# A change to a kernel

A Trainium2 kernel in Tile. Each change is traced through the code before it is run; then its result is given, and at the end why.

## The inputs

From the reference program:

~~~python
D_MODEL = 1024
BATCH = 1
SEQ = 1024
DEPTH = 1
CTX_LEN = 256
GRID_W = 64
W_LRU = 1024
LRU_HEADS = 16
LRU_HEAD_DIM = W_LRU // LRU_HEADS
CONV_W = 4
LRU_C = 8.0
W_FFT = 512
FFT_GROUPS = 4
FFT_GROUP_DIM = W_FFT // FFT_GROUPS
W_POOL = 512
POOL_WINDOWS = (2, 4, 8, 16)
POOL_GROUPS = len(POOL_WINDOWS)
POOL_GROUP_DIM = W_POOL // POOL_GROUPS
N_BRANCH = 3
IN_COLS = 2 * W_LRU + 2 * W_FFT + 2 * W_POOL + N_BRANCH * D_MODEL
SPLIT_POINTS = tuple(int(v) for v in np.cumsum([W_LRU, W_LRU, W_FFT, W_FFT, W_POOL, W_POOL]))
RMS_EPS = 1e-6
POS_BASE = 10000.0
kernel_name = "hybrid_rglru_fourier_pool_dit"
_first_inputs = setup_inputs
_narrow_inputs = setup_inputs
~~~

The reference program's inputs, by name, type and shape:

~~~text
x: float32 [1, 1024, 1024]
c: float32 [1, 1024]
ctx: float32 [1, 256, 1024]
c_ctx: float32 [1024]
norm_g: float32 [1, 1024]
ada_w: float32 [1, 1024, 3072]
ada_b: float32 [1, 3072]
w_in: float32 [1, 1024, 7168]
conv_w: float32 [1, 4, 1024]
conv_b: float32 [1, 1024]
lru_wa: float32 [1, 2, 16, 64, 64]
lru_ba: float32 [1, 2, 1024]
lru_wx: float32 [1, 2, 16, 64, 64]
lru_bx: float32 [1, 2, 1024]
lru_lam: float32 [1, 2, 1024]
fft_w: float32 [1, 4, 128, 128]
pool_w: float32 [1, 4, 128, 128]
pool_scale: float32 [1, 512]
proj_a: float32 [1, 1024, 1024]
proj_b: float32 [1, 512, 1024]
proj_c: float32 [1, 512, 1024]
w_out: float32 [1, 1024, 1024]
final_g: float32 [1024]
~~~

## The kernel

This version passes the check below. Parts that the changes do not touch are left out, as marked.

~~~python
from contextlib import ExitStack
import concourse.bass as bass
import concourse.tile as tile
from concourse import mybir
from concourse._compat import with_exitstack
F32 = mybir.dt.float32
F32R = mybir.dt.float32r
AF = mybir.ActivationFunctionType
ALU = mybir.AluOpType
D = 1024
T = 1024
TC = 256
NK = 8
HALF = 512
EPS = 1e-6
WINS = (2, 4, 8, 16)
O_NG, O_AB, O_CW, O_CB, O_BA, O_BX, O_LAM, O_PS = 0, 8, 32, 64, 72, 88, 104, 120
N_SMALL = 124
B_ULRU, B_ZLRU, B_UF, B_ZF, B_UP, B_ZP, B_G = 0, 8, 16, 20, 24, 28, 32
@with_exitstack
def tile_hybrid_mixer(
# ... lines 22 to 41 left out
    k_row: bass.AP,
    k_col: bass.AP,
    out: bass.AP,
    dbg=None,
):
# ... lines 47 to 69 stand in the diff
        return pacc.tile([128, 1024], F32, tag="acc", name=name)
# ... lines 71 to 79 stand in the diff
    def f(t):
        return t.bitcast(F32)
    def act(o, i, func=AF.Identity, **kw):
        S.activation(out=o, in_=i, func=func, **kw)
    def tt(o, a, b, op):
        V.tensor_tensor(o, a, b, op=op)
    def stt(o, a, s, b, op0, op1, **kw):
        V.scalar_tensor_tensor(o, a, s, b, op0=op0, op1=op1, **kw)
    def dump(name, ap):
        if dbg is not None and name in dbg:
            SP.dma_start(out=dbg[name], in_=ap)
    def split(hi, lo, src, eng="act", low="dve"):
        if eng == "act":
            S.copy(hi, src)
        elif eng == "pool":
            G.tensor_scalar(hi, src, 1.0, 0.0, op0=ALU.mult, op1=ALU.add)
        else:
            V.tensor_copy(hi, src)
        (G if low == "pool" else V).tensor_tensor(lo, src, f(hi), op=ALU.subtract)
    class Weight:
# ... lines 100 to 107 left out
        def low(self, eng):
            eng.tensor_tensor(self.lo, self.raw, f(self.hi), op=ALU.subtract)
            self.raw = None
        def ready(self, eng="act", low="dve"):
            if self.raw is not None:
                self.mk()
                split(self.hi, self.lo, self.raw, eng, low)
                self.raw = None
            return self
    class Queue:
# ... lines 118 to 120 left out
        def load(self, n):
            while len(self.made) < min(n, len(self.items)):
                key, src, shape, two = self.items[len(self.made)]
                self.made.append((key, Weight(key, src, shape, two)))
        def start(self):
            self.load(self.AHEAD)
        def get(self, key):
            for k, w in self.made:
                if k == key:
                    return w
            raise KeyError(key)
        def take(self, key, eng="act", ahead=1, low="dve"):
            assert self.items[self.pos][0] == key, (key, self.items[self.pos][0])
            self.load(self.pos + 1 + max(self.AHEAD, ahead))
            w = self.made[self.pos][1].ready(eng, low)
            for n in range(ahead):
                if self.pos + 1 + n < len(self.made):
                    self.made[self.pos + 1 + n][1].ready(eng, low)
            self.made[self.pos] = (key, None)
            self.pos += 1
            return w
    def mm3(o, pairs, first=True, last=True):
        n = len(pairs)
        for i, (wh, wl, xh, xl) in enumerate(pairs):
            PE.matmul(out=o, lhsT=wl, rhs=xh, start=first and i == 0, stop=False)
            PE.matmul(out=o, lhsT=wh, rhs=xl, start=False, stop=False)
            PE.matmul(out=o, lhsT=wh, rhs=xh, start=False, stop=last and i == n - 1)
    sml = const.tile([128, N_SMALL], F32, name="sml")
# ... lines 149 to 157 left out
    c8 = sc[:, 48:64]
    c4 = sc[:, 64:80]
    tmp = [sc[:, 80 + 16 * i:96 + 16 * i] for i in range(4)]
    rss = sc[:, 144:160]
    ht = {}
    ch = [None] * 2
    cl = [None] * 2
    def hs(k, h):
        return ht[k, h][:, 0:HALF], ht[k, h][:, HALF:T]
    def proj_half(o, w, h, ks=range(NK), **kw):
        mm3(o[:, h * HALF:(h + 1) * HALF],
            [(w.hi[:, k, :], w.lo[:, k, :]) + hs(k, h) for k in ks], **kw)
# ... lines 170 to 172 left out
    def item(key):
# ... lines 174 to 177 left out
        n = int(key[-1])
        if key[:-1] == "bd":
            return key, bdw[n], (128, 4, 128), True
        if key[:-1] == "pa":
            return key, pa[n], KK, False
# ... lines 183 to 190 stand in the diff
    with tc.manual_schedule():
        later = []
        def flush():
            todo = later[:]
            later.clear()
            for t in todo:
                t()
# ... lines 198 to 201 left out
        act(rss[:, 0:1], eps, AF.Exp)
        SP.dma_start(out=sml, in_=small)
        SP.dma_start(out=edge, in_=k_edge)
        SP.dma_start(out=pos, in_=k_pos)
        xt = [f4(f"x{k}") for k in range(NK)]
# ... lines 207 to 215 stand in the diff
        SP.dma_start(out=sb[0], in_=cc[0:1, :].to_broadcast([128, 1024]))
        load_ada(0)
        wt["u0"] = Weight("wu0", in_block(B_ULRU))
        load_ada(1)
        wt["z0"] = Weight("wz0", in_block(B_ZLRU))
        load_ada(2)
# ... lines 222 to 228 stand in the diff
            v = xt[k][:, h0 * HALF:h1 * HALF].rearrange("p (r c) -> p r c", c=64)
            m = (h1 - h0) * n
            if k < 4:
                e = pos[:, k * 16 + h0 * n:k * 16 + h1 * n].unsqueeze(2).to_broadcast([128, m, 64])
# ... lines 233 to 241 stand in the diff
        def warm_up(n):
            for _ in range(n):
                PE.matmul(out=pre_ps[:, 0:512], lhsT=warm[:, 0:128], rhs=warm, start=True, stop=True)
        def rstd_part(vs, pss):
            for v, ps in zip(vs, pss):
                act(v, ps, AF.Ln, scale=1.0 / D, bias=eps)
            for v in vs:
                act(v, v, AF.Exp, scale=-0.5)
        def dot_v(t, v, dst):
# ... lines 251 to 264 left out
        def xr(k, sl, eng):
            eng.tensor_tensor(xt[k][:, sl], xt[k][:, sl], rstd[:, sl], op=ALU.mult)
        def h_hi(k):
            sc_, sh_ = gsc[0][:, k:k + 1], shc[0][:, k:k + 1]
            for h in range(2):
                act(hs(k, h)[0], xt[k][:, H[h]], bias=sh_, scale=sc_)
            for h in range(2):
                act(xt[k][:, H[h]], xt[k][:, H[h]], bias=sh_, scale=sc_)
        def h_lo(k, eng):
            for h in range(2):
                hi, lo = hs(k, h)
                eng.tensor_tensor(lo, xt[k][:, H[h]], f(hi), op=ALU.subtract)
        def wave(k, names):
            for n in range(3):
# ... lines 279 to 286 stand in the diff
        def ctx_dot(m, eng):
            k, is_sh = m // 2, m % 2
            eng(ada_t.pop(k if is_sh else 8 + k), 1, (shc if is_sh else gsc)[1][:, k:k + 1])
        lam = sml[:, O_LAM:O_LAM + 16]
        t0, t1, t2, t3 = tmp
# ... lines 292 to 310 left out
        ps = [sm("ss0"), sm("ss1")]
# ... lines 312 to 333 left out
        V.tensor_copy(wt["u0"].mk(), wt["u0"].raw)
# ... lines 335 to 344 left out
        fix(1, 0)
        xr(1, FULL, V)
        xr(2, FULL, G)
        wt["z1"].ready("pool", "pool")
# ... lines 349 to 355 stand in the diff
        mod(2)
        h_lo(1, V)
        wave(1, ("u0", "z0"))
# ... lines 359 to 370 stand in the diff
            new_h(k)
            h_hi(k)
            if k < NK - 1:
                mod(k + 1)
# ... lines 375 to 394 left out
        psc = sm("ssc")
        rc = rstd[:, 0:TC]
        sq = junkg[0]
        def ctx_square():
            for i in range(2):
                act(junkg[i], cx[i].rearrange("p k t -> p (k t)"), AF.Square)
            G.tensor_tensor(sq, sq, junkg[1], op=ALU.add)
            for n in (2 * TC, TC):
                G.tensor_tensor(sq[:, 0:n], sq[:, 0:n], sq[:, n:2 * n], op=ALU.add)
        def ctx_sum():
            PE.matmul(out=psc[:, 0:TC], lhsT=ones, rhs=sq[:, 0:TC], start=True, stop=True)
        def ctx_scale(k):
            fix(k, 1)
            v = cx[k // 4][:, k % 4, :]
            stt(v, v, gsc[1][:, k:k + 1], rc, ALU.mult, ALU.mult)
            act(ch[k // 4][:, k % 4, :], v, bias=shc[1][:, k:k + 1])
        def ctx_low(k):
            v = cx[k // 4][:, k % 4, :]
            stt(cl[k // 4][:, k % 4, :], v, shc[1][:, k:k + 1], f(ch[k // 4])[:, k % 4, :], ALU.add, ALU.subtract)
        A = {}
        def preload(func):
            act(rss[:, 0:1], eps, func)
        def U(j, eng="pool", low="dve"):
            w = wt[f"u{j}"] = queue.take(f"u{j}", eng, 2, low)
            pacc_t[f"u{j}"] = acc(f"u{j}")
            for h in range(2):
                proj_half(pacc_t[f"u{j}"], w, h)
        def C(j):
            w = wt.pop(f"u{j}")
            o = pacc_t[f"c{j}"] = sm(f"c{j}")
            mm3(o[:, 0:TC], [(w.hi[:, k, :], w.lo[:, k, :], ch[k // 4][:, k % 4, :], cl[k // 4][:, k % 4, :])
                             for k in range(NK)])
        def Z(j, eng="pool"):
            w = queue.take(f"z{j}", eng)
            pacc_t[f"z{j}"] = acc(f"z{j}")
# ... lines 430 to 566 stand in the diff
            stt(t, t, 1.0, sbg, ALU.mult, ALU.mult, accum_out=gtc[:, d:d + 1])
            tt(gtc[:, d:d + 1], gtc[:, d:d + 1], sml[:, O_AB + 16 + d:O_AB + 17 + d], ALU.add)
        ops = {}
# ... lines 570 to 581 stand in the diff
            tt(a, c, a, ALU.subtract)
            tt(c, c, b, ALU.subtract)
            tt(d, d, c, ALU.subtract)
        def op_split(kk, eng="dve", low="pool"):
            for nm, src in zip(("T3", "T1", "T2", "T4"), quarters.pop(kk)):
# ... lines 587 to 622 stand in the diff
            def prep(self, i):
                x11, x12 = (self.raw[0][:, sl] for sl in H)
                x21, x22 = (self.raw[1][:, sl] for sl in H)
                if i == 0:
# ... lines 627 to 635 left out
                elif i == 4:
                    src = x12
                    G.tensor_tensor(src, src, self.s, op=ALU.subtract)
                elif i == 5:
                    src = x21
# ... lines 641 to 650 stand in the diff
                     for kk in range(4)])
            def evac(self, i):
                ps = self.ps.pop(i)[:, 0:HALF]
                if i < 2:
                    t = self.t[i] = f2(f"c{self.n}_{i}")
# ... lines 656 to 703 stand in the diff
                V.tensor_copy(u[:, 512:513], ue[:, 256:257])
                keep(f"UF{g}", u)
            return [sums, differences, cosines, sines]
        def pool(g, u):
            w = WINS[g]
            hw = w // 2
            st = [u]
# ... lines 711 to 719 stand in the diff
                return go
            def tail():
                cur = st[-1]
                sf = p1.tile([128, 16], F32, tag="t1", name=f"sf{g}")
# ... lines 724 to 731 left out
                if hw > 1:
                    ro = 15 + sum(x // 2 - 1 for x in WINS[:g])
                    tt(q[:, T - hw + 1:T], sf[:, 1:hw], edge[:, ro:ro + hw - 1], ALU.mult)
                    tt(q[:, T - hw + 1:T], q[:, T - hw + 1:T], u[:, T - hw + 1:T], ALU.subtract)
# ... lines 736 to 750 stand in the diff
                pairs.append(Pair(len(pairs), *todo[len(pairs)]))
            return pairs[n]
        def prep_to(n):
            nonlocal done
# ... lines 755 to 784 stand in the diff
        def y_split(j):
            yh[j], yl[j] = r4(f"yh{j}"), r4(f"yl{j}")
            split(yh[j], yl[j], yf[j])
# ... lines 788 to 803 stand in the diff
                if i == 0:
                    queue2.start()
                if i == 3:
                    queue2.get("pa0").ready()
                for j in ((0,), (1, 2), (3,), (4,), (5,))[i - 2] if i > 1 else ():
                    y_split(j)
# ... lines 810 to 823 stand in the diff
                    mm3(o[:, H[h]], [(w.hi[:, k, :], w.lo[:, k, :], yh[k][:, H[h]], yl[k][:, H[h]]) for k in ks],
                        first=0 in ks, last=NK - 1 in ks)
            flush()
            tt(g, g, o, ALU.mult)
        tabs = {}
        TW = (774, 1024, 512)
        def load_tabs():
            off = 0
            for n, wd in enumerate(TW):
                lo = f4(f"tf{n}", (128, wd))
                SP.dma_start(out=lo, in_=k_tab[:, off:off + wd])
                tabs[n] = lo
                off += wd
# ... lines 837 to 843 stand in the diff
                n, sl = 0, slice(b * 258, (b + 1) * 258)
            elif cls < 3:
                n, sl = 1, slice((cls - 1) * 512 + b * 256, (cls - 1) * 512 + (b + 1) * 256)
            else:
                n, sl = 2, slice(b * 256, (b + 1) * 256)
# ... lines 849 to 855 left out
        def group_dft():
            cg, fw = pq["cg"], pq["fw"]
            pq["h"], pq["l"] = [], []
            for n in range(2):
                ps = sm(f"pq{n}")
                PE.matmul(out=ps, lhsT=cg[:, n * 128:(n + 1) * 128], rhs=fw, start=True, stop=True)
                hi, lo = r2(f"pqh{n}"), r2(f"pql{n}")
# ... lines 863 to 866 left out
        def load_fold(g):
            w = fetch(f"UF{g}", f4(f"fo{g}"))
            fh, fl = r4(f"fh{g}"), r4(f"fl{g}")
            ex = p1.tile([128, 2, 128], F32R, tag="t1", name=f"ex{g}")
# ... lines 871 to 875 left out
        def S1(g):
            fh, fl, ex = ff.pop(("f", g))
            o, o2 = acc(f"s1_{g}"), sm(f"s1e_{g}")
            for b in range(8):
                n = b // 4
                ph, pl = pq["h"][n][:, g * 128:(g + 1) * 128], pq["l"][n][:, g * 128:(g + 1) * 128]
                sl = slice(b * 128, (b + 1) * 128)
# ... lines 883 to 885 left out
            ah, al = r4(f"ah{g}"), r4(f"al{g}")
            split(ah, al, o)
            xe = p1.tile([128, 2, 128], F32R, tag="t1", name=f"xe{g}")
            split(xe[:, 0, :], xe[:, 1, :], o2[:, 0:128])
# ... lines 890 to 902 stand in the diff
                    prs.append((ah[:, sl], al[:, sl]) + table(cls, b))
                if cls == 0:
# ... lines 905 to 913 stand in the diff
            cv = c[:, 0:512].rearrange("p (k e) -> p k e", e=2)
            tt(cv, cv, sv, ALU.add)
            z = fetch(f"ZF{g}", f4(f"zf{g}"))
            tt(y[:, 0:512], y[:, 0:512], z[:, 0:512], ALU.mult)
# ... lines 918 to 920 left out
        def load_poolw():
            raw = f4("pwf", (128, 512))
# ... lines 923 to 925 left out
        def load_pool(g):
# ... lines 927 to 929 left out
        def MP(g):
            ph, pl = ff.pop(("p", g))
            o = acc(f"mp{g}")
            sl = slice(g * 128, (g + 1) * 128)
# ... lines 934 to 944 left out
        group_dft()
        split_tabs()
        load_poolw()
        load_fold(0)
        def run(keys):
# ... lines 950 to 956 stand in the diff
                sl = slice(h * HALF, (h + 1) * HALF)
                mm3(o[:, sl], [(w.hi[:, g0 + g, :], w.lo[:, g0 + g, :], ys[g][0][:, sl],
                                ys[g][1][:, sl]) for g in range(4)])
        gtb = f4("gtb")
# ... lines 961 to 964 left out
        def gate_row(h):
            ps = sm(f"gt{h}")
            PE.matmul(out=ps, lhsT=ones, rhs=diag[h].rearrange("p d c -> p (d c)"), start=True, stop=True)
            S.copy(gtb[:, H[h]], ps)
        ident = p1.tile([128, 128], F32, tag="t1", name="ident")
        SP.dma_start(out=ident, in_=k_mat[:, 128:256])
# ... lines 971 to 997 left out
                gate_row(d - 4)
            if d > 4:
                load_wo(d - 5)
        mh, ml = [None] * 8, [None] * 8
# ... lines 1002 to 1008 stand in the diff
            woh[k], wol[k] = r4(f"woh{k}"), r4(f"wol{k}")
            split(woh[k], wol[k], raw, "act", "pool")
        for d in range(8):
            if d < 6:
# ... lines 1013 to 1022 left out
            g2, m = gates.pop((2, d)), macc[d]
            tt(g2, g2, o, ALU.mult)
            tt(m, m, g2, ALU.add)
        msplit(7)
        dump("m2", f(ml[7]))
        fgt = f4("fgt")
        SP.dma_start(out=fgt, in_=fg.to_broadcast([128, 1024]))
        colt = f2("colt")
# ... lines 1031 to 1037 stand in the diff
                SP.dma_start(out=er[r * 64:(r + 1) * 64, :],
                             in_=k_row[2 * i + r:2 * i + r + 1, :].to_broadcast([64, 512]))
            G.tensor_tensor(xp[i][:, 0:512], xp[i][:, 0:512], er, op=ALU.add)
            G.tensor_tensor(xp[i][:, 512:1024], xp[i][:, 512:1024], colt, op=ALU.add)
        for i in range(3):
            load_res(i)
        po = {}
        def WO(i, ks, first, last):
            if first:
                po[i] = acc(f"o{i}")
            for h in range(2):
                sl = slice(h * HALF, (h + 1) * HALF)
                mm3(po[i][:, sl], [(mh[k][:, i * 128:(i + 1) * 128], ml[k][:, i * 128:(i + 1) * 128],
                                    woh[k][:, sl], wol[k][:, sl]) for k in ks], first=first, last=last)
        def finish(i):
# ... lines 1053 to 1056 left out
            for h in range(2):
                sl = slice(h * HALF, (h + 1) * HALF)
# ... lines 1059 to 1064 left out
            for h in range(2):
                sl = slice(h * HALF, (h + 1) * HALF)
# ... lines 1067 to 1122 left out
    th = lambda k: 2 * np.pi * ((t * k[None, :]) % 1024) / 1024
    ke, ko = 2 * np.arange(256), 2 * np.arange(256) + 1
    ke0 = 2 * np.arange(258)
    ce = np.cos(th(ke0))
# ... lines 1127 to 1129 left out
    co, se, so = np.cos(th(ko)), np.sin(th(ke)), np.sin(th(ko))
# ... lines 1131 to 1144 left out
    bd = np.zeros((8, 128, 4, 128), np.float32)
# ... lines 1146 to 1171 left out
def kernel(**inputs):
# ... lines 1173 to 1176 left out
    for name, a in zip(_NAMES, _layout(inputs)):
        arrays[f"in_{name}"] = a
        args.append(nc.dram_tensor(f"in_{name}", a.shape, mybir.dt.from_np(a.dtype), kind="ExternalInput").ap())
    args.append(nc.dram_tensor("out", (T, D), F32, kind="ExternalOutput").ap())
# ... lines 1181 to 1184 left out
~~~

## The check

Each version is built for the chip and then run in the instruction-level simulator with its race detector on. The run must end, and the outputs must be finite and agree with the reference within bounds. A version can fail by a data race, a semaphore race, a deadlock, NaN or inf, wrong values, a read of memory that it has not written, or a refusal by the build. The simulator fills memory that was never written with NaN and refuses most reads of bytes that still belong to an earlier tile. Tile gives a tile its slot at its first write; tiles of one tag take their slots in the order in which the code first writes them, while other ready work may be reordered; a deadlock over slots is found when the kernel is built.

## Change 1, to the kernel above

~~~diff
--- before.py
+++ after.py
@@ -47,23 +47,18 @@
     nc = tc.nc
     V, S, G, PE, SP = nc.vector, nc.scalar, nc.gpsimd, nc.tensor, nc.sync
     const = ctx.enter_context(tc.tile_pool(name="const", bufs=1))
-    p4 = ctx.enter_context(tc.tile_pool(name="p4", bufs=37))
-    p5 = ctx.enter_context(tc.tile_pool(name="p5", bufs=9))
-    p2 = ctx.enter_context(tc.tile_pool(name="p2", bufs=4))
+    p4 = ctx.enter_context(tc.tile_pool(name="p4", bufs=46))
+    p2 = ctx.enter_context(tc.tile_pool(name="p2", bufs=8))
     p1 = ctx.enter_context(tc.tile_pool(name="p1", bufs=3))
-    pacc = ctx.enter_context(tc.tile_pool(name="pacc", bufs=3, space=bass.MemoryType.PSUM))
+    pacc = ctx.enter_context(tc.tile_pool(name="pacc", bufs=2, space=bass.MemoryType.PSUM))
     pd = ctx.enter_context(tc.tile_pool(name="pd", bufs=1, space=bass.MemoryType.DRAM))
-    psm = ctx.enter_context(tc.tile_pool(name="psm", bufs=2, space=bass.MemoryType.PSUM))
+    psm = ctx.enter_context(tc.tile_pool(name="psm", bufs=4, space=bass.MemoryType.PSUM))
     def f4(name, shape=(128, 1024)):
         return p4.tile(list(shape), F32, tag="t4", name=name)
-    def f5(name, n=1280):
-        return p5.tile([128, n], F32, tag="t5", name=name)
     def f2(name, shape=(128, 512)):
         return p2.tile(list(shape), F32, tag="t2", name=name)
     def r4(name, shape=(128, 1024)):
         return p4.tile(list(shape), F32R, tag="t4", name=name)
-    def r5(name, n=1280):
-        return p5.tile([128, n], F32R, tag="t5", name=name)
     def r2(name, shape=(128, 512)):
         return p2.tile(list(shape), F32R, tag="t2", name=name)
     def acc(name):
@@ -71,9 +66,10 @@
     def sm(name):
         return psm.tile([128, 512], F32, tag="sm", name=name)
     kept = {}
-    def keep(key, t):
-        d = kept[key] = pd.tile([128, 1024], F32, tag="k_" + key, name="k_" + key)
-        SP.dma_start(out=d, in_=t)
+    def keep(key, t, part=slice(0, 1024)):
+        if key not in kept:
+            kept[key] = pd.tile([128, 1024], F32, tag="k_" + key, name="k_" + key)
+        SP.dma_start(out=kept[key][:, part], in_=t)
     def fetch(key, t):
         SP.dma_start(out=t, in_=kept.pop(key))
         return t
@@ -183,8 +179,7 @@
         if key[:-1] == "pb":
             return key, pb[n], KK, False
         return key, pc[n], KK, False
-    seq = ("u1 z2 z3 bd0 z4 g0 bd1 u2 z5 bd2 u3 z6 bd3 u4 z7 bd4 u5 g1 bd5 u6 g2 bd6 u7 g3 bd7 g4 "
-           "g5").split()
+    seq = "u1 z2 z3 u2 u3 u4 u5 u6 u7".split()
     queue = Queue([item(k) for k in seq])
     seq = ("pa0 pa1 pa2 pa3 pa4 pa5 pa6 pa7 pb0 pb1 pb2 pb3 pc0 pc1 pc2 pc3").split()
     queue2 = Queue([item(k) for k in seq])
@@ -207,9 +202,9 @@
         ada_t = {}
         def load_ada(k):
             for n in (8 + k, k):
-                ada_t[n] = f5(f"ada{n}", 1024) if n in (12, 13, 14, 15) else f4(f"ada{n}")
+                ada_t[n] = f4(f"ada{n}")
                 SP.dma_start(out=ada_t[n], in_=ada[n])
-        sb = [f5("sb0", 1024), f5("sb1", 1024)]
+        sb = [f4("sb0"), f4("sb1")]
         wt = {}
         for k in range(NK):
             SP.dma_start(out=xt[k], in_=xT[k])
@@ -222,7 +217,6 @@
         wt["z1"] = Weight("wz1", in_block(B_ZLRU + 1))
         load_ada(3)
         SP.dma_start(out=sb[1], in_=cc[1:2, :].to_broadcast([128, 1024]))
-        load_ada(4)
         cx = []
         def add_pos(k, h0=0, h1=2):
             n = HALF // 64
@@ -233,9 +227,9 @@
             else:
                 e = pos[:, 64 + (k - 4) * 64:64 + (k - 3) * 64].unsqueeze(1).to_broadcast([128, m, 64])
             V.tensor_tensor(v, v, e, op=ALU.add)
-        rstd = f5("rstd", 1024)
+        rstd = f4("rstd")
         junk = p2.tile([128, 1024], mybir.dt.bfloat16, tag="t2", name="junk")
-        junkg = [f5("junkg0", 1024), f5("junkg1", 1024)]
+        junkg = [f4("junkg0"), f4("junkg1")]
         pre_ps = acc("warm")
         H = [slice(0, HALF), slice(HALF, T)]
         FULL = slice(0, T)
@@ -279,8 +273,10 @@
                 for nm in names:
                     w, o = wt[nm], pacc_t[nm]
                     for h in range(2):
-                        PE.matmul(out=o[:, H[h]], lhsT=(w.lo if n == 1 else w.hi)[:, k, :], rhs=hs(k, h)[n // 2],
+                        PE.matmul(out=bank(o, h), lhsT=(w.lo if n == 1 else w.hi)[:, k, :], rhs=hs(k, h)[n // 2],
                                   start=k == 0 and n == 0, stop=k == NK - 1 and n == 2)
+        def bank(o, h):
+            return o[h] if isinstance(o, list) else o[:, H[h]]
         def new_h(k):
             for h in range(2):
                 ht[k, h] = r4(f"h{k}_{h}")
@@ -349,7 +345,7 @@
         for k in range(3, NK):
             xr(k, FULL, G)
         h_lo(0, V)
-        pacc_t = {"u0": acc("u0"), "z0": acc("z0"), "z1": acc("z1")}
+        pacc_t = {"u0": acc("u0"), "z0": acc("z0"), "z1": [sm("z1a"), sm("z1b")]}
         wave(0, ("u0", "z0"))
         new_h(1)
         h_hi(1)
@@ -359,12 +355,11 @@
         wave(0, ("z1",))
         wave(1, ("z1",))
         act(sb[1], sb[1], AF.Silu)
-        load_ada(5)
         dots = list(range(16))
         for k in range(2, NK):
-            if k + 4 < NK:
-                load_ada(k + 4)
-            if k == 4:
+            if k + 2 < NK:
+                load_ada(k + 2)
+            if k == 6:
                 for i in range(2):
                     cx.append(f4(f"cx{i}", (128, 4, TC)))
                     SP.dma_start(out=cx[i], in_=cT[i])
@@ -430,137 +425,152 @@
             for h in range(2):
                 proj_half(pacc_t[f"z{j}"], w, h)
         def ZA(j):
-            A["sz", j] = f4(f"sz{j}")
-            act(A["sz", j], pacc_t.pop(f"z{j}"), AF.Silu)
-        def conv_center(j, o, ps, n):
-            act(o, ps[:, 0:n], bias=sml[:, O_CB + j:O_CB + j + 1], scale=sml[:, O_CW + 16 + j:O_CW + 17 + j])
-        def conv_taps(j, o, ps, n):
-            cw = lambda i: sml[:, O_CW + i * 8 + j:O_CW + i * 8 + j + 1]
-            stt(o[:, 2:n], ps[:, 0:n - 2], cw(0), o[:, 2:n], ALU.mult, ALU.add)
-            stt(o[:, 1:n], ps[:, 0:n - 1], cw(1), o[:, 1:n], ALU.mult, ALU.add)
-            stt(o[:, 0:n - 1], ps[:, 1:n], cw(3), o[:, 0:n - 1], ALU.mult, ALU.add)
-        def CVL0(j):
-            A["xc", j] = f5(f"xc{j}")
-            conv_center(j, A["xc", j][:, TC:], pacc_t[f"u{j}"], T)
-        def CVL1(j):
-            conv_taps(j, A["xc", j][:, TC:], pacc_t.pop(f"u{j}"), T)
-        def CVL(j):
-            CVL0(j)
-            CVL1(j)
+            z = f4(f"sz{j}")
+            o = pacc_t.pop(f"z{j}")
+            if isinstance(o, list):
+                for h in range(2):
+                    act(z[:, H[h]], o[h], AF.Silu)
+            else:
+                act(z, o, AF.Silu)
+            keep(f"z{j}", z)
+        def conv_center(j, o, u, n):
+            act(o, u[:, 0:n], bias=sml[:, O_CB + j:O_CB + j + 1], scale=sml[:, O_CW + 16 + j:O_CW + 17 + j])
+        def conv_tap(j, o, u, n, i):
+            cw = sml[:, O_CW + i * 8 + j:O_CW + i * 8 + j + 1]
+            if i < 2:
+                stt(o[:, 2 - i:n], u[:, 0:n - 2 + i], cw, o[:, 2 - i:n], ALU.mult, ALU.add)
+            else:
+                stt(o[:, 0:n - 1], u[:, 1:n], cw, o[:, 0:n - 1], ALU.mult, ALU.add)
+        def conv(j, u):
+            xc = A["xc", j] = f4(f"xc{j}")
+            def last():
+                conv_tap(j, xc, u, T, 3)
+                if j % 2:
+                    keep(f"xc{j}", A.pop(("xc", j)))
+            return [lambda: conv_center(j, xc, u, T), lambda: conv_tap(j, xc, u, T, 0),
+                    lambda: conv_tap(j, xc, u, T, 1), last]
+        xcc = [f4(f"xcc{i}") for i in range(2)]
+        kxcc = pd.tile([128, 2048], F32, tag="k_xcc", name="k_xcc")
         def CVC(j):
-            xc = A["xc", j]
-            ps = pacc_t.pop(f"c{j}")
-            conv_center(j, xc[:, 0:TC], ps, TC)
-            conv_taps(j, xc[:, 0:TC], ps, TC)
-            xh, xl = A["xh", j], A["xl", j] = r5(f"xh{j}"), r5(f"xl{j}")
-            split(xh, xl, xc, "dve")
-        def CV(j):
-            CVL(j)
-            CVC(j)
-        def BD(j):
-            w = queue.take(f"bd{j}", "pool")
-            xh, xl = A.pop(("xh", j)), A.pop(("xl", j))
-            small_ps = None
-            for m, (dr, kind) in enumerate(((0, "r"), (0, "i"), (1, "r"), (1, "i"))):
-                o = acc(f"bd{j}_{m}")
-                if m % 2 == 0:
-                    small_ps = sm(f"bdc{j}_{m}")
-                oc = small_ps[:, (m % 2) * TC:(m % 2 + 1) * TC]
-                for lo, hi, dst in ((TC, TC + HALF, o[:, 0:HALF]), (TC + HALF, TC + T, o[:, HALF:T]), (0, TC, oc)):
-                    mm3(dst, [(w.hi[:, m, :], w.lo[:, m, :], xh[:, lo:hi], xl[:, lo:hi])])
-                g = A[kind, j, dr] = f5(f"{kind}{j}_{dr}")
-                bcol = (O_BA if kind == "r" else O_BX) + dr * 8 + j
-                bias = sml[:, bcol:bcol + 1]
-                lat = g[:, TC:] if dr == 0 else g[:, 0:T]
-                cxt = g[:, 0:TC] if dr == 0 else g[:, T:]
-                act(lat, o, AF.Sigmoid, bias=bias)
-                act(cxt, oc, AF.Sigmoid, bias=bias)
-        def IX(j):
-            xc = A.pop(("xc", j))
-            i0, i1 = A["i", j, 0], A["i", j, 1]
-            G.tensor_tensor(i0, i0, xc, op=ALU.mult)
-            G.tensor_tensor(i1[:, 0:T], i1[:, 0:T], xc[:, TC:], op=ALU.mult)
-            G.tensor_tensor(i1[:, T:], i1[:, T:], xc[:, 0:TC], op=ALU.mult)
-        def EXP(j):
-            for dr in range(2):
-                a = A["a", j, dr] = f5(f"a{j}_{dr}")
-                r = A["r", j, dr]
-                act(a, r, AF.Exp, scale=c8[:, dr * 8 + j:dr * 8 + j + 1])
-                act(r, r, AF.Tanh, scale=c4[:, dr * 8 + j:dr * 8 + j + 1])
-        def SQ(j):
-            for dr in range(2):
-                r = A["r", j, dr]
+            o = xcc[j // 4][:, (j % 4) * TC:(j % 4 + 1) * TC]
+            u = pacc_t.pop(f"c{j}")
+            conv_center(j, o, u, TC)
+            for i in (0, 1, 3):
+                conv_tap(j, o, u, TC, i)
+            if j % 4 == 3:
+                SP.dma_start(out=kxcc[:, (j // 4) * T:(j // 4 + 1) * T], in_=xcc[j // 4])
+        GATES = ((0, "r"), (1, "r"), (0, "i"), (1, "i"))
+        def lru(j):
+            t = {}
+            def weight(dr, kind):
+                n = 2 * dr + (kind == "i")
+                return t["wh"][:, n, :], t["wl"][:, n, :]
+            def bias(dr, kind):
+                b = (O_BA if kind == "r" else O_BX) + dr * 8 + j
+                return sml[:, b:b + 1]
+            def col(v, dr):
+                return v[:, dr * 8 + j:dr * 8 + j + 1]
+            def load():
+                xc = t["xc"] = A.pop(("xc", j)) if j % 2 == 0 else fetch(f"xc{j}", f4(f"xc{j}"))
+                t["xcc"] = p1.tile([128, TC], F32, tag="t1", name=f"xcc{j}")
+                SP.dma_start(out=t["xcc"], in_=kxcc[:, j * TC:(j + 1) * TC])
+                t["wf"] = f2(f"bd{j}_f", (128, 4, 128))
+                SP.dma_start(out=t["wf"], in_=bdw[j])
+                t["xh"], t["xl"] = r4(f"xh{j}"), r4(f"xl{j}")
+                split(t["xh"], t["xl"], xc, "act", "pool")
+            def split_small():
+                x = t["xs"] = r2(f"xs{j}")
+                split(x[:, 0:TC], x[:, TC:], t["xcc"], "dve")
+                t["wh"], t["wl"] = r2(f"bd{j}_h", (128, 4, 128)), r2(f"bd{j}_l", (128, 4, 128))
+                split(t["wh"], t["wl"], t.pop("wf"), "act")
+            def gates_c():
+                o = t["oc"] = acc(f"bdc{j}")
+                x = t.pop("xs")
+                for n, (dr, kind) in enumerate(GATES):
+                    mm3(o[:, n * TC:(n + 1) * TC], [weight(dr, kind) + (x[:, 0:TC], x[:, TC:])])
+            def gate(dr, kind):
+                o = t["o", kind] = acc(f"bd{kind}{j}_{dr}")
+                for h in range(2):
+                    mm3(o[:, H[h]], [weight(dr, kind) + (t["xh"][:, H[h]], t["xl"][:, H[h]])])
+            def sigmoid(dr, kind):
+                g = t[kind] = f4(f"{kind}{j}_{dr}")
+                act(g, t.pop(("o", kind)), AF.Sigmoid, bias=bias(dr, kind))
+            def sigmoid_c():
+                g, o = t["gc"], t.pop("oc")
+                for n, (dr, kind) in enumerate(GATES):
+                    act(g[:, n * TC:(n + 1) * TC], o[:, n * TC:(n + 1) * TC], AF.Sigmoid, bias=bias(dr, kind))
+            def p2():
+                gates_c()
+                preload(AF.Sigmoid)
+            def p3():
+                t["gc"] = f4(f"gc{j}")
+                sigmoid_c()
+                gate(0, "r")
+            def p4():
+                sigmoid(0, "r")
+                gate(0, "i")
+            def p5():
+                sigmoid(0, "i")
+                i = t["gc"][:, 2 * TC:].rearrange("p (d t) -> p d t", d=2)
+                tt(i, i, t.pop("xcc").unsqueeze(1).to_broadcast([128, 2, TC]), ALU.mult)
+            def exp(dr):
+                a = t["a"] = f4(f"a{j}_{dr}")
+                r = t["r"]
+                act(a, r, AF.Exp, scale=col(c8, dr))
+                act(r, r, AF.Tanh, scale=col(c4, dr))
+                G.tensor_tensor(t["i"], t["i"], t["xc"], op=ALU.mult)
+            def p6():
+                a, r = f2(f"ac{j}"), t["gc"]
+                t["ac"] = a
+                for dr in range(2):
+                    sl = slice(dr * TC, (dr + 1) * TC)
+                    act(a[:, sl], r[:, sl], AF.Exp, scale=col(c8, dr))
+                    act(r[:, sl], r[:, sl], AF.Tanh, scale=col(c4, dr))
+                exp(0)
+            def p7():
+                r = t["gc"][:, 0:2 * TC]
                 act(r, r, AF.Sqrt)
-        def BB(j, dr):
-            a, r, i = A["a", j, dr], A["r", j, dr], A["i", j, dr]
-            stt(r, a, 1.0, r, ALU.add, ALU.mult)
-            tt(r, r, i, ALU.mult)
-        def SCAN(j, dr):
-            a, b, o = A.pop(("a", j, dr)), A.pop(("r", j, dr)), A["i", j, dr]
-            if dr:
-                a, b, o = a[:, ::-1], b[:, ::-1], o[:, ::-1]
-            V.tensor_tensor_scan(o, a, b, 0.0, op0=ALU.mult, op1=ALU.add)
-        def Y(j):
-            h = A.pop(("i", j, 0))[:, TC:]
-            y = A["y", j] = A.pop(("sz", j))
-            tt(h, h, A.pop(("i", j, 1))[:, 0:T], ALU.add)
-            tt(y, y, h, ALU.mult)
-            keep(f"y{j}", A.pop(("y", j)))
-        def gate_evac(b, d):
-            def e(o):
-                g = f4(f"g{b}_{d}")
-                act(g, o, AF.Sigmoid)
-                keep(f"g{b}_{d}", g)
-            return e
-        def P(key, evac, eng="act", low="dve"):
-            w = queue.take(key, eng, 1, low)
-            o = acc(key)
-            for h in range(2):
-                proj_half(o, w, h)
-            flush()
-            evac(o)
-        ctx_square()
-        ZA(0)
-        U(1, "pool", "pool")
-        ctx_sum()
-        ZA(1)
-        rstd_part([rc], [psc[:, 0:TC]])
-        CVL0(0)
-        ch[:] = [r4(f"ch{i}", (128, 4, TC)) for i in range(2)]
-        cl[:] = [r4(f"cl{i}", (128, 4, TC)) for i in range(2)]
-        while dots:
-            ctx_dot(dots.pop(0), dot_v)
-        for k in range(NK):
-            ctx_scale(k)
-            if k:
-                ctx_low(k - 1)
-        ctx_low(NK - 1)
-        Z(2)
-        CVL1(0)
-        C(0)
-        C(1)
-        ZA(2)
-        CVC(0)
-        CVL(1)
-        CVC(1)
-        Z(3)
-        preload(AF.Sigmoid)
-        BD(0)
-        EXP(0)
-        IX(0)
-        SQ(0)
-        ZA(3)
-        Z(4)
-        BB(0, 0)
-        SCAN(0, 0)
-        BB(0, 1)
-        SCAN(0, 1)
-        P("g0", gate_evac(0, 0), "pool", "pool")
-        Y(0)
-        BD(1)
+                act(t["r"], t["r"], AF.Sqrt)
+            def p8():
+                a, r, i = t["ac"], t["gc"][:, 0:2 * TC], t["gc"][:, 2 * TC:]
+                stt(r, a, 1.0, r, ALU.add, ALU.mult)
+                tt(r, r, i, ALU.mult)
+                V.tensor_tensor_scan(i[:, 0:TC], a[:, 0:TC], r[:, 0:TC], 0.0, op0=ALU.mult, op1=ALU.add)
+                V.tensor_tensor_scan(i[:, TC:][:, ::-1], a[:, TC:][:, ::-1], r[:, TC:][:, ::-1], 0.0,
+                                     op0=ALU.mult, op1=ALU.add)
+                t["s"] = i[:, TC - 1:TC], i[:, TC:TC + 1]
+            def bb(dr):
+                a, r, i = t["a"], t["r"], t["i"]
+                stt(r, a, 1.0, r, ALU.add, ALU.mult)
+                tt(r, r, i, ALU.mult)
+            def scan(dr):
+                a, b, o = t.pop("a"), t.pop("r"), t.pop("i")
+                t["h", dr] = o
+                if dr:
+                    a, b, o = a[:, ::-1], b[:, ::-1], o[:, ::-1]
+                V.tensor_tensor_scan(o, a, b, t["s"][dr], op0=ALU.mult, op1=ALU.add)
+            def p10():
+                scan(0)
+                gate(1, "r")
+                preload(AF.Sigmoid)
+            def p11():
+                sigmoid(1, "r")
+                gate(1, "i")
+            def p13():
+                exp(1)
+                t.pop("xc")
+                t["z"] = fetch(f"z{j}", f4(f"z{j}"))
+            def p17():
+                G.tensor_tensor(t["h", 0], t["h", 0], t["h", 1], op=ALU.add)
+            def p18():
+                y = t.pop("z")
+                tt(y, y, t["h", 0], ALU.mult)
+                keep(f"y{j}", y)
+            return [load, split_small, p2, p3, p4, p5, p6, p7, p8, lambda: bb(0), p10, p11, lambda: sigmoid(1, "i"), p13,
+                    lambda: act(t["r"], t["r"], AF.Sqrt), lambda: bb(1), lambda: scan(1), p17, p18]
         adg = {}
         def gate_load(d):
-            adg[d] = f5(f"adg{d}", 1024)
+            adg[d] = f4(f"adg{d}")
             SP.dma_start(out=adg[d], in_=ada[16 + d])
         def gate_dot(d):
             t = adg.pop(d)
@@ -570,12 +580,8 @@
         for kk in range(4):
             ops["Y11", kk], ops["Y21", kk], ops["Y22", kk] = hs(kk, 0), hs(kk + 4, 0), hs(kk + 4, 1)
         quarters = {}
-        def op_whole(kk):
-            t = [f4(f"qa{kk}"), f4(f"qb{kk}")]
-            q = quarters[kk] = [t[n // 2][:, H[n % 2]] for n in range(4)]
-            for o, (k, h) in zip(q, ((kk, 1), (kk, 0), (kk + 4, 1), (kk + 4, 0))):
-                hi, lo = hs(k, h)
-                G.tensor_tensor(o, f(hi), f(lo), op=ALU.add)
+        for kk in range(4):
+            quarters[kk] = xt[kk][:, H[1]], xt[kk][:, H[0]], xt[kk + 4][:, H[1]], xt[kk + 4][:, H[0]]
         def op_sums(kk):
             a, b, c, d = quarters[kk]
             tt(b, a, b, ALU.subtract)
@@ -587,36 +593,51 @@
                 t = r4(f"{nm}_{kk}")
                 ops[nm, kk] = t[:, 0:HALF], t[:, HALF:T]
                 split(t[:, 0:HALF], t[:, HALF:T], src, eng, low)
-        for j in range(2, 8):
-            EXP(j - 1)
-            IX(j - 1)
-            SQ(j - 1)
-            U(j)
-            if j > 5:
-                op_sums(j - 6)
-                op_split(j - 6)
-            BB(j - 1, 0)
-            SCAN(j - 1, 0)
+        def run_all(pieces):
+            for p in pieces:
+                p()
+        ctx_square()
+        ZA(0)
+        U(1, "pool", "pool")
+        ctx_sum()
+        ZA(1)
+        rstd_part([rc], [psc[:, 0:TC]])
+        cv0 = conv(0, pacc_t["u0"])
+        cv0[0]()
+        ch[:] = [r4(f"ch{i}", (128, 4, TC)) for i in range(2)]
+        cl[:] = [r4(f"cl{i}", (128, 4, TC)) for i in range(2)]
+        while dots:
+            ctx_dot(dots.pop(0), dot_v)
+        for k in range(NK):
+            ctx_scale(k)
+            if k:
+                ctx_low(k - 1)
+        ctx_low(NK - 1)
+        run_all(cv0[1:])
+        Z(2)
+        C(0)
+        C(1)
+        ZA(2)
+        run_all(conv(1, pacc_t["u1"]))
+        op_sums(0)
+        op_split(0, "act")
+        CVC(0)
+        CVC(1)
+        Z(3)
+        for j in range(2, NK):
+            if j < 5:
+                op_sums(j - 1)
+                op_split(j - 1, "act")
+            wt[f"u{j}"] = queue.take(f"u{j}", "act", 1)
             C(j)
-            CV(j)
-            if j < 6:
-                ZA(j + 2)
-            preload(AF.Sigmoid)
-            BB(j - 1, 1)
-            SCAN(j - 1, 1)
-            if j < 5:
-                Z(j + 3)
-            else:
-                P(f"g{j - 4}", gate_evac(0, j - 4), "pool")
-            Y(j - 1)
-            if j > 4:
-                op_whole(j - 5)
-            BD(j)
+            if j == 2:
+                ZA(3)
+            CVC(j)
         PROD = ("Y11", "T1", "Y21", "T2", "Y22", "T3", "T4")
         class Pair:
             def __init__(self, n, keys, func):
                 self.n, self.keys, self.func = n, keys, func
-                self.raw = [f4(k + "_f") if n else f5(k + "_f", 1024) for k in keys]
+                self.raw = [f4(k + "_f") for k in keys]
                 for t, k in zip(self.raw, keys):
                     SP.dma_start(out=t, in_=item(k)[1].rearrange("p k o -> p (k o)"))
                 self.w, self.ps, self.t = [None] * 7, {}, {}
@@ -641,10 +662,10 @@
                     G.tensor_tensor(src, x11, src, op=ALU.subtract)
                 else:
                     src = x22
-                w = self.w[i] = r5(f"w{self.n}_{i}", 1024)
+                w = self.w[i] = r4(f"w{self.n}_{i}")
                 split(w[:, 0:HALF], w[:, HALF:T], src)
             def product(self, i):
-                ps = self.ps[i] = (sm if i in (1, 4) else acc)(f"p{self.n}_{i}")
+                ps = self.ps[i] = sm(f"p{self.n}_{i}")
                 w, self.w[i] = self.w[i], None
                 mm3(ps[:, 0:HALF],
                     [(w[:, kk * 128:(kk + 1) * 128], w[:, HALF + kk * 128:HALF + (kk + 1) * 128]) + ops[PROD[i], kk]
@@ -656,48 +677,59 @@
                     S.copy(t, ps)
                     return
                 a, d = self.t[0], self.t[1]
+                whole = self.keys[0][0] in "uU"
                 if i == 2:
-                    self.out = [f4(self.keys[0]), f4(self.keys[1])]
-                    tt(self.out[0][:, H[0]], a, ps, ALU.add)
+                    if whole:
+                        self.out = [f4(k) for k in self.keys]
+                        self.part = lambda b, h: self.out[b][:, H[h]]
+                    else:
+                        self.part = lambda b, h: f2(f"{self.keys[b]}_{h}")
+                    o = self.part(0, 0)
+                    tt(o, a, ps, ALU.add)
+                    self.finish(0, 0, o)
                 elif i == 3:
                     tt(a, a, ps, ALU.add)
                     self.t[2] = f2(f"c{self.n}_2")
                     G.tensor_tensor(self.t[2], a, d, op=ALU.add)
                 elif i == 4:
-                    tt(self.out[0][:, H[1]], self.t[2], ps, ALU.add)
-                    self.finish(0)
+                    o = self.part(0, 1)
+                    tt(o, self.t[2], ps, ALU.add)
+                    self.finish(0, 1, o)
                 elif i == 5:
                     tt(a, a, ps, ALU.add)
-                    G.tensor_tensor(self.out[1][:, H[1]], a, d, op=ALU.add)
+                    o = self.part(1, 1)
+                    G.tensor_tensor(o, a, d, op=ALU.add)
+                    self.finish(1, 1, o)
                 else:
-                    tt(self.out[1][:, H[0]], a, ps, ALU.add)
-                    self.finish(1)
-            def finish(self, b):
-                o, key = self.out[b], self.keys[b]
-                if key[:2] == "UF":
-                    extra.extend(fold(int(key[2]), o))
-                elif key[:2] == "UP":
-                    extra.extend(pool(int(key[2]), o))
-                else:
-                    if self.func is not None:
-                        act(o, o, self.func)
-                    keep(key, o)
+                    o = self.part(1, 0)
+                    tt(o, a, ps, ALU.add)
+                    self.finish(1, 0, o)
+            def finish(self, b, h, o):
+                key = self.keys[b]
+                if key[0] in "uU":
+                    if b != h:
+                        return extra.extend({"u": conv, "UF": lambda g, u: fold(g, u),
+                                             "UP": lambda g, u: pool(g, u)}[key[:-1]](int(key[-1]), self.out[b]))
+                    return
+                if self.func is not None:
+                    act(o, o, self.func)
+                keep(key, o, H[h])
         extra = []
         def fold(g, u):
             t = []
             def sums():
-                t.append(f5(f"fold{g}"))
+                t.append(f4(f"fold{g}"))
                 ue = t[0][:, 0:513]
                 tt(ue[:, 1:512], u[:, 1:512], u[:, 1023:512:-1], ALU.add)
                 V.tensor_copy(ue[:, 0:513:512], u[:, 0:513:512])
             def differences():
-                tt(t[0][:, 641:1152], u[:, 1:512], u[:, 1023:512:-1], ALU.subtract)
+                tt(t[0][:, 513:1024], u[:, 1:512], u[:, 1023:512:-1], ALU.subtract)
             def cosines():
                 ue = t[0][:, 0:513]
                 tt(u[:, 0:256], ue[:, 0:256], ue[:, 512:256:-1], ALU.add)
                 tt(u[:, 256:512], ue[:, 0:256], ue[:, 512:256:-1], ALU.subtract)
             def sines():
-                ue, uo = t[0][:, 0:513], t[0][:, 640:1152]
+                ue, uo = t[0][:, 0:513], t[0][:, 512:1024]
                 tt(u[:, 513:768], uo[:, 1:256], uo[:, 511:256:-1], ALU.subtract)
                 tt(u[:, 769:1024], uo[:, 1:256], uo[:, 511:256:-1], ALU.add)
                 V.tensor_copy(u[:, 768:769], uo[:, 256:257])
@@ -711,9 +743,7 @@
             def double(n):
                 def go():
                     cur = st[-1]
-                    nx = f5(f"pd{g}_{n}") if len(st) % 2 else f4(f"pd{g}_{n}")
-                    if len(st) > 2:
-                        nx = st[-2]
+                    nx = st[-2] if len(st) > 2 else f4(f"pd{g}_{n}")
                     tt(nx[:, n:T], cur[:, n:T], cur[:, 0:T - n], ALU.add)
                     V.tensor_copy(nx[:, 0:n], cur[:, 0:n])
                     st.append(nx)
@@ -736,15 +766,13 @@
                 keep(f"UP{g}", q[:, 0:T])
             return [double(2 ** n) for n in range(g + 1)] + [tail]
         todo = []
-        for n in ("F0", "F2", "P0", "P2"):
-            a, b = n, n[0] + str(int(n[1]) + 1)
-            todo.append((("U" + a, "U" + b), None))
-            todo.append((("Z" + a, "Z" + b), AF.Silu))
-        for a, b in zip("g6 h0 h2 h4 h6 i0 i2 i4 i6".split(), "g7 h1 h3 h5 h7 i1 i3 i5 i7".split()):
-            todo.append(((a, b), AF.Sigmoid))
+        for k in ("g0 g2 z4 u2 g4 g6 z6 h0 u4 h2 h4 h6 ZF0 u6 ZF2 ZP0 ZP2 i0 i2 UF0 UF2 UP0 UP2 i4 i6").split():
+            func = {"g": AF.Sigmoid, "h": AF.Sigmoid, "i": AF.Sigmoid, "z": AF.Silu, "Z": AF.Silu}.get(k[0])
+            todo.append(((k, k[:-1] + str(int(k[-1]) + 1)), func))
         pairs = []
         steps = [(n, i) for n in range(len(todo)) for i in range(7)]
-        LOOK = 4
+        LOOK = 3
+        LRU0, LRUN = 2, 18
         done = 0
         def pair(n):
             while len(pairs) < min(len(todo), n + 1):
@@ -755,30 +783,15 @@
             while done < min(len(steps), n):
                 m, q = steps[done]
                 pair(m).prep(q)
-                if q == (3 if m > 6 else 5):
-                    pair(m + 1) if m + 1 < len(todo) else None
+                if q == 4 and m + 1 < len(todo):
+                    pair(m + 1)
                 done += 1
+        at = {}
+        for j in range(NK):
+            for n, p in enumerate(lru(j)):
+                at.setdefault(LRU0 + LRUN * j + n, []).append(p)
         pair(0)
-        op_sums(2)
-        op_split(2, "dve", "dve")
-        EXP(7)
-        IX(7)
-        SQ(7)
-        op_whole(3)
-        queue.get("g5").ready("dve")
-        P("g4", gate_evac(0, 4))
-        op_sums(3)
-        prep_to(1)
-        op_split(3, "dve", "pool")
-        BB(7, 0)
-        SCAN(7, 0)
         prep_to(LOOK)
-        BB(7, 1)
-        SCAN(7, 1)
-        P("g5", gate_evac(0, 5))
-        prep_to(4)
-        for k in range(4):
-            ht.pop((k, 1))
         yf, yh, yl = [None] * 8, [None] * 8, [None] * 8
         def y_load(j):
             yf[j] = fetch(f"y{j}", f4(f"yf{j}"))
@@ -788,16 +801,6 @@
         for st, (n, i) in enumerate(steps):
             prep_to(st + 1 + LOOK)
             pairs[n].product(i)
-            if st == 3:
-                Y(7)
-            if (n, i) == (7, 0):
-                sbg = f5("sbg", 1024)
-                SP.dma_start(out=sbg, in_=cc[0:1, :].to_broadcast([128, 1024]))
-                act(sbg, sbg, AF.Silu)
-            if i == 0 and 7 < n < 16:
-                gate_load(n - 8)
-            if i == 4 and 7 < n < 16:
-                gate_dot(n - 8)
             if n == len(todo) - 1:
                 for j in ((0, 1), (2, 3), (4, 5), (6, 7))[i] if i < 4 else ():
                     y_load(j)
@@ -810,14 +813,17 @@
             if st:
                 m, q = steps[st - 1]
                 pairs[m].evac(q)
+            for p in at.pop(st, ()):
+                p()
             if extra:
                 extra.pop(0)()
+        assert not extra and not at
         pairs[steps[-1][0]].evac(steps[-1][1])
         pairs.clear()
         macc = [None] * 8
         def PA(d):
             w = queue2.take(f"pa{d}")
-            g = macc[d] = fetch(f"g0_{d}" if d < 6 else f"g{d}", f4(f"m{d}"))
+            g = macc[d] = fetch(f"g{d}", f4(f"m{d}"))
             o = acc(f"pa{d}")
             for ks in [(k,) for k in range(NK)] if d == 0 else [range(NK)]:
                 for h in range(2):
@@ -837,7 +843,7 @@
         def split_tabs():
             for n, wd in enumerate(TW):
                 raw = tabs[n]
-                tabs[n] = (r5(f"th{n}", wd), r5(f"tl{n}", wd))
+                tabs[n] = (r4(f"th{n}", (128, wd)), r4(f"tl{n}", (128, wd)))
                 split(*tabs[n], raw)
         def table(cls, b):
             if cls == 0:
@@ -890,13 +896,13 @@
             ff["a", g] = (ah, al, xe)
         ysb, ysc = [None] * 4, [None] * 4
         def bsplit(y, name):
-            h, l = r5(name + "h", 1024), r4(name + "l")
+            h, l = r4(name + "h"), r4(name + "l")
             split(h, l, y)
             return h, l
         def S2(g):
             ah, al, xe = ff.pop(("a", g))
-            o, o2 = acc(f"s2_{g}"), sm(f"s2e_{g}")
-            for cls, dst in ((0, o2[:, 0:258]), (1, o[:, 512:768]), (2, o[:, 0:256]), (3, o[:, 256:512])):
+            ce, co, sv = sm(f"ce{g}"), sm(f"co{g}"), sm(f"sv{g}")
+            for cls, dst in ((0, ce[:, 0:258]), (1, co[:, 0:256]), (2, sv[:, 0:256]), (3, sv[:, 256:512])):
                 prs = []
                 for b in range(2):
                     sl = slice(cls * 256 + b * 128, cls * 256 + (b + 1) * 128)
@@ -905,9 +911,9 @@
                     prs.append((xe[:, 0, :], xe[:, 1, :]) + table(0, 2))
                 mm3(dst, prs)
             c = f4(f"cs{g}")
-            S.copy(c[:, 0:513:2], o2[:, 0:257])
-            S.copy(c[:, 1:512:2], o[:, 512:768])
-            sv = o[:, 0:512].rearrange("p (e k) -> p k e", e=2)
+            S.copy(c[:, 0:513:2], ce[:, 0:257])
+            S.copy(c[:, 1:512:2], co[:, 0:256])
+            sv = sv.rearrange("p (e k) -> p k e", e=2)
             y = f4(f"yb{g}")
             tt(y[:, 0:512].rearrange("p (k e) -> p k e", e=2), c[:, 0:512].rearrange("p (k e) -> p k e", e=2), sv,
                ALU.subtract)
@@ -950,7 +956,14 @@
             for key in keys.split():
                 kind, g = key[:-1], int(key[-1])
                 {"A": PA, "p": load_pool, "s1": S1, "s2": S2, "f": load_fold, "mp": MP}[kind](g)
+        sbg = f4("sbg")
+        SP.dma_start(out=sbg, in_=cc[0:1, :].to_broadcast([128, 1024]))
+        act(sbg, sbg, AF.Silu)
+        for d in range(NK):
+            gate_load(d)
         run("A1 s10 f1 A2 s20 s11 f2 A3 s21 s12 f3 A4 s22 s13 A5 s23 A6 A7")
+        for d in range(NK):
+            gate_dot(d)
         flush()
         def PB(w, ys, o, g0=0):
             for h in range(2):
@@ -1002,7 +1015,7 @@
         def msplit(d):
             m = macc[d]
             macc[d] = None
-            mh[d], ml[d] = r5(f"mh{d}", 1024) if d < 4 else r4(f"mh{d}"), r4(f"ml{d}")
+            mh[d], ml[d] = r4(f"mh{d}"), r4(f"ml{d}")
             split(mh[d], ml[d], m)
         def split_wo(k):
             raw = wol[k]
@@ -1031,7 +1044,7 @@
         SP.dma_start(out=colt, in_=k_col)
         xp = {}
         def load_res(i):
-            xp[i] = f5(f"xr{i}", 1024)
+            xp[i] = f4(f"xr{i}")
             er = f2(f"er{i}")
             SP.dma_start(out=xp[i], in_=xn[i * 128:(i + 1) * 128, :])
             for r in range(2):
~~~

### Trace

1. Hunks in order.
- Pools: `t4` 37 to 46 slots, `t5` (9) gone, `t2` 4 to 8, `pacc` 3 to 2, `psm` 2 to 4; `keep` gains `part`.
- `seq` is cut to u1 z2 z3 u2..u7.
- ada, sb, rstd and junkg move to `t4`; the ada loads start later.
- `z1` becomes two `sm` banks through `bank`.
- The branch code becomes `conv` pieces and `lru(j)` with 19 pieces; context goes through `kxcc`.
- `quarters` now alias `xt`; the prologue is rewritten.
- `Pair` outputs go to `f2` halves unless the key is u/U; all products use `sm`.
- `fold` packs into 1024 columns; `pool` uses `f4`.
- `todo` has 25 pairs, `LOOK` is 3, and the `at` table runs the lru pieces.
- PA fetches `g{d}`; tables, `bsplit`, mh and xr use `t4`; S2 uses three `sm` tiles.
- `sbg` and eight `gate_load` calls move before `run(...)`, and the `gate_dot` calls after it.

2. SBUF space. After: 46*4096 + 8*2048 + 3*1024 = 188416 + 16384 + 3072 = 207872 bytes. Before: 37*4096 + 9*5120 + 4*2048 + 3072 = 208896. The const pool does not grow, so the new total is 1024 bytes smaller. PSUM is 2*4096 + 4*2048 = 16384 bytes, the 16 KiB of a partition. Space is fine.

3. PSUM start-up. With two `acc` slots, does `z0` wait for ever on `warm`? Between `wave(0, ("u0", "z0"))` and the first `z1` wave no printed line calls `warm_up`, and the old three slots already needed `warm` free by then. `u1` follows `ZA(0)`, which frees z0. `Z(2)` follows `run_all(cv0[1:])`, which frees u0. `ss0, ss1, z1a, z1b` fill `sm`, and `ssc` takes a freed one.

4. Values in `lru`. `GATES` puts r0, r1, i0, i1 in `gc`. The forward context state is `i[:, TC-1:TC]`. The reversed scan ends at the first context element, `i[:, TC:TC+1]`. The old layout scanned context before latent in both directions, so each carried state is the right one. The four 256-column groups of `gates_c` share banks in pairs, but each group closes before the next starts; the Trainium skill's PSUM page says `first_mm` clears bits and not data, so a finished neighbour survives.

5. Is everything written before it is read? u2/u3 are pair 3 (steps 21 to 27), with conv pieces from step 26; lru(2) loads at 38 and lru(3) at 56. u4 is pair 8 (steps 56 to 62), needed at 74. u6 is pair 13 (91 to 97), needed at 110. z4 is needed at 87 and made by about 21; z6 (pair 6, steps 42 to 48) is needed at 123. lru(7) ends at 2+126+18 = 146 of 175. Both halves of an `out` tile are written when `b != h` fires: (0,1) after (0,0), (1,0) after (1,1).

6. `fold`: `differences` writes 513:1024, 511 columns. `uo` starts at 512, but its element 0 is never read, so `ue[:, 512]` is intact. `quarters` list xt halves in the order of the old `op_whole`. Both agree.

7. Slots inside the step loop. At step 29, while `prep_to(33)` loads pair 5: ops take 28 (12 h tiles, 16 T tiles), w 4, raws 4, u2 and u3 2, xc2 1, and lru(1) holds xc, xh, xl, gc, r, i, a = 7. The sum is 46 of 46, which just fits. Step 64 gives 46 too. For `t2` at step 75: c tiles 3, the scratch `s` 1 (its line is left out; taken as `t2`), wf, xs, wh, wl 4 = 8 of 8. These close with nothing to spare.

8. The stretch around `run("A1 s10 f1 A2 s20 s11 f2 A3 s21 s12 f3 A4 s22 s13 A5 s23 A6 A7")`. Before it stand `sbg = f4("sbg")` and `for d in range(NK): gate_load(d)`, whose DMA `SP.dma_start(out=adg[d], in_=ada[16 + d])` is the first write of each tile. Their last reads are in `gate_dot`, `stt(t, t, 1.0, sbg, ...)`, written after `run`. So 9 `t4` slots are held through the whole run. Formerly loads and dots were spread over pairs 8 to 15, and nothing of them survived into this stretch.

9. Do the other live tiles leave room? At A5, with s22 and s13 done and s23 to come:
- yh, yl for eight k, read by PA(5), PA(6), PA(7): 16.
- macc 0 to 4: 5.
- ysb for g = 0, 1, 2, each `r4(name + "h"), r4(name + "l")`: 6.
- tables: `tabs[n] = (r4(...), r4(...))` for three n, needed by S2(3): 6.
- `ff["a", 3]`: ah, al from s13: 2.
- adg 8 and sbg 1: 9.
That is 44. `take("pa4")` with ahead=1 has made pa5 ready, so its hi and lo add 2 (the body of `Weight` is left out, but its full-size `hi` and `lo` can only be `t4`): 46. PA(5) then runs `take("pa5")`, which readies pa6, and fetches `m5`, needing more slots. The pool weights from `load_poolw`, whose reader MP is not in this run, add at least one more. The demand is about 50 against 46.

10. Could the old version have been equally full? Without the nine the same point needs about 41 tiles, over 37 + 9 slots: `t5` had six tables and three `bsplit` highs, exactly 9, and `t4` the rest. It fitted. Moving the gate tiles in breaks it.

11. Can something release a slot in time? Macc, yh and yl are read by later work. The tables and ah/al wait for S2(3), after A5. The adg tiles wait for `gate_dot`, which stands behind PA(5)'s `tt(g, g, o, ALU.mult)` on the Vector queue; that product needs `m5`, which needs a slot. If the order written under `tc.manual_schedule()` is kept, the dots cannot free their slots before that product. A scheduler that hoists the dots, whose inputs are ready, would free them.

12. Remaining places. S2 takes three `sm` tiles of four, and its copies follow. PA reads `g{d}`, all kept by pairs g0 to g6. mh and xr come after the y tiles die. No further fault is evident.

13. Weighing. Values, hand-offs and PSUM close, and the step loop fits exactly. The run after it overcommits `t4` because nine gate tiles are parked across it. The expected failure is a slot deadlock found at the build. The doubt lies in the unprinted `Weight` and `load_poolw` lines and in how strictly manual order is held.

Verdict before the run: it deadlocks (chance of passing: 27 in 100).

### Result

The version deadlocked.

~~~text
DeadlockException: Deadlock detected!
Tile u1_f_466 (needed by I-467, InstDMACopy from kernel.py::99) is waiting for a slot of tag 't4' of pool 'p4' (bufs=46); all of that tag's slots are held by ada10_122, ada11_128, ada12_309, ada13_343, ada14_377, ada15_412, ada2_124, ada3_130, ada4_311, ada5_345, ada6_379, ada7_414, cx0_448, cx1_450, h0_0_228, h0_1_229, h1_0_272, h1_1_273, h2_0_313, h2_1_314, h3_0_347, h3_1_348, h4_0_381, h4_1_382, h5_0_416, h5_1_417, h6_0_452, h6_1_453, junkg0_135, junkg1_136, rstd_133, sb1_100, wu0_h_214, wu0_l_215, wz0_h_230, wz0_l_231, wz1_h_245, wz1_l_246, x0_91, x1_92, x2_93, x3_94, x4_95, x5_96, x6_97,  [cut]
If the tiles on a line above must be live at the same time, raise bufs= for their tag or give some of them another tag.
  line 1194, in kernel: with tile.TileContext(nc) as tc:
~~~

## Trying a fix

The DMA that first writes `u1_f` finds all 46 `t4` slots held. The printed holders are 12 ada, 2 `cx`, 14 h, 2 `junkg`, `rstd`, `sb1`, 6 weight halves and x0 to x6: 45. The message is cut there; the last is likely `x7`. Before the change, the printed uses of an x tile ended at `h_lo`, because `op_whole` rebuilt the quarters from h. The new `quarters[kk] = xt[kk]...` reads all eight again in `op_sums`, so even finished x tiles stay held while `h7_0` and `h7_1` are still to come. The repair must end the x lifetimes early; rebuilding beside each `op_sums` does so without touching the weight lookahead. The same slip, tiles parked across a full stretch, is the eight `gate_load` calls before `run`; each should meet its `gate_dot`.

~~~diff
--- before.py
+++ after.py
@@ -581,7 +581,12 @@
             ops["Y11", kk], ops["Y21", kk], ops["Y22", kk] = hs(kk, 0), hs(kk + 4, 0), hs(kk + 4, 1)
         quarters = {}
-        for kk in range(4):
-            quarters[kk] = xt[kk][:, H[1]], xt[kk][:, H[0]], xt[kk + 4][:, H[1]], xt[kk + 4][:, H[0]]
+        def op_whole(kk):
+            t = [f4(f"qa{kk}"), f4(f"qb{kk}")]
+            q = quarters[kk] = [t[n // 2][:, H[n % 2]] for n in range(4)]
+            for o, (k, h) in zip(q, ((kk, 1), (kk, 0), (kk + 4, 1), (kk + 4, 0))):
+                hi, lo = hs(k, h)
+                G.tensor_tensor(o, f(hi), f(lo), op=ALU.add)
         def op_sums(kk):
+            op_whole(kk)
             a, b, c, d = quarters[kk]
             tt(b, a, b, ALU.subtract)
@@ -962,7 +967,6 @@
         for d in range(NK):
             gate_load(d)
+            gate_dot(d)
         run("A1 s10 f1 A2 s20 s11 f2 A3 s21 s12 f3 A4 s22 s13 A5 s23 A6 A7")
-        for d in range(NK):
-            gate_dot(d)
         flush()
         def PB(w, ys, o, g0=0):
~~~

Finished x tiles now release during start-up, at least five by `u1_f`, which leaves room for it and for h7. Each rebuild costs two tiles beside four T tiles, about 42 of 46 at the last one. The gate tiles pass singly before `run`, so they no longer meet the A5 peak. Risks remain: the step loop reaches 46 of 46 and `t2` 8 of 8, and unprinted weight, scratch and PSUM lines may need one more. Passing is somewhat likelier than not. Chance of passing: 64 in 100.

The patched version passed the check.

The pass confirms that the start-up fault is cured. The patched version was not run on a chip. It gives up reusing x for the quarters, and the gate dots now also precede `run`, each written right after its load. "The gate tiles pass singly" is too strong: no printed line makes a load wait for the dot before it, but every dot is now written before `run`. The gate hunk was not tested alone, so its need is unproven. "The repair must end the x lifetimes early" is too strong: earlier `ctx_dot` calls could free `ada` slots. "about 42 of 46" rests on the unprinted lookahead.

## Why change 1 failed

The rule, from the text of the check above, is that tiles of one tag are first written in code order, so a first write cannot wait for a release that itself depends on that write or on a first write behind it. Before the change `op_whole` read only h halves and wrote fresh tiles ahead of `op_sums`, so x slots came back during start-up. The patch again takes the quarters from h and leaves the pool sizes alone, which cures the fault for the check.

On a chip. The build stops while the instructions are being ordered, so no program exists and nothing reaches a chip.

The trace in hindsight. The trace's verdict was right, but by a wrong cause: steps 9 to 11 and 13 place the cycle at the gate tiles, while the build stopped far earlier, in start-up. Step 7 counts `t4` only inside the step loop and skips the prologue. Step 6 compared only the order of the halves, not how long `quarters` keeps x alive. Step 12's "No further fault is evident" is false. Step 9's 44 plus 2 recounts correctly, but what follows rests on the unprinted `Weight` and `load_poolw`, and no run reached that overcommit: the patched version removes it together with the first fault. Step 7 also takes the scratch `s` as `t2` without its line.

To carry over. When a change makes later code read a tile that used to die early, recount that tag's live tiles at every first write between the old and new last reads, starting with the prologue.
